# Two-layer hybrid encoder with neighbourhood attention, RG-LRU and convolutional feed-forward

A Trainium2 kernel in Tile, and a series of changes to it. Each change is traced through the code, then its result is given.

Activations are held transposed, with features on the 128 partitions and 512 tokens along the free dimension, and every weight-matrix product runs as three TensorE matmuls on high and low float32r parts of both operands. Weights stream in as 1024-column chunks in the order of `weight_plan`; `chunk` asserts that order while loads and splits run ahead of use. Per layer the kernel runs the input projection, the recurrent branch as VectorE scans, eight attention heads on four query blocks each, the output projection and the gated feed-forward. Each PSUM tile fills one 2 KiB bank and is read out by VectorE or ScalarE into tagged SBUF tiles. The framework derives the semaphores from tile accesses, and a slot passes to the next tile of its tag when the earlier tile's readers are done.

## The reference

~~~python
import math
import jax, jax.numpy as jnp
from jax import lax
import numpy as np
D_MODEL = 1024
BATCH = 1
SEQ = 512
DEPTH = 2
GRID_W = 64
D_MIX = D_MODEL
N_ATT_HEADS = 8
HEAD_DIM = 64
D_ATT = N_ATT_HEADS * HEAD_DIM
D_LRU = D_MIX - D_ATT
N_LRU_BLOCKS = 8
LRU_BLOCK = D_LRU // N_LRU_BLOCKS
WIN_H_MAX = 8
WIN_W = 16
CONV_LRU = 4
LRU_PAD = (2, 1)
LRU_C = 8.0
D_FF = 3 * D_MODEL
CONV_FFN = 3
D_IN = 3 * D_ATT + 2 * D_LRU
EPS = 1e-6
kernel_name = "hymba_natten_rglru_convffn_encoder"
def rmsnorm(x, g):
    xf = x.astype(jnp.float32)
    y = xf * lax.rsqrt(jnp.mean(xf * xf, axis=-1, keepdims=True) + EPS)
    return (y * g.astype(jnp.float32)).astype(x.dtype)
def depthwise_conv(x, w, b, pad):
    c = x.shape[-1]
    y = lax.conv_general_dilated(
        x, w[:, None, :].astype(x.dtype), window_strides=(1,), padding=[pad],
        dimension_numbers=("NWC", "WIO", "NWC"), feature_group_count=c)
    return y + b.astype(x.dtype)
def neighbourhood_attention(q, k, v, rel_bias):
    bsz, s, h, dh = q.shape
    rows = s // GRID_W
    kh = min(WIN_H_MAX, rows)
    qg = q.reshape(bsz, rows, GRID_W, h, dh)
    kg = k.reshape(bsz, rows, GRID_W, h, dh)
    vg = v.reshape(bsz, rows, GRID_W, h, dh)
    col = jnp.arange(GRID_W)
    col_start = jnp.clip(col - WIN_W // 2, 0, GRID_W - WIN_W)
    key_cols = col_start[:, None] + jnp.arange(WIN_W)[None, :]
    dc = key_cols - col[:, None] + (WIN_W - 1)
    scale = dh ** -0.5
    def row_block(args):
        r, q_row = args
        row_start = jnp.clip(r - kh // 2, 0, rows - kh)
        k_band = lax.dynamic_slice_in_dim(kg, row_start, kh, axis=1)
        v_band = lax.dynamic_slice_in_dim(vg, row_start, kh, axis=1)
        k_win = k_band[:, :, key_cols]
        v_win = v_band[:, :, key_cols]
        sc = jnp.einsum("bqhd,biqjhd->bhqij", q_row, k_win,
                        preferred_element_type=jnp.float32) * scale
        dr = row_start + jnp.arange(kh) - r + (WIN_H_MAX - 1)
        bias = rel_bias[:, dr[None, :, None], dc[:, None, :]]
        sc = sc + bias.astype(jnp.float32)[None]
        p = jax.nn.softmax(sc.reshape(bsz, h, GRID_W, kh * WIN_W), axis=-1)
        p = p.reshape(bsz, h, GRID_W, kh, WIN_W).astype(v.dtype)
        return jnp.einsum("bhqij,biqjhd->bqhd", p, v_win)
    out = lax.map(row_block, (jnp.arange(rows), jnp.moveaxis(qg, 1, 0)))
    return jnp.moveaxis(out, 0, 1).reshape(bsz, s, h * dh)
def linear_scan(a, u, reverse):
    def combine(left, right):
        a_l, u_l = left
        a_r, u_r = right
        return a_l * a_r, a_r * u_l + u_r
    _, hs = lax.associative_scan(combine, (a, u), reverse=reverse, axis=1)
    return hs
def rg_lru(x, w_gate, b_gate, lam, reverse):
    bsz, s, _ = x.shape
    xb = x.reshape(bsz, s, N_LRU_BLOCKS, LRU_BLOCK)
    g = jnp.einsum("bsnc,gncd->gbsnd", xb, w_gate).reshape(2, bsz, s, D_LRU)
    g = g.astype(jnp.float32) + b_gate.astype(jnp.float32)[:, None, None, :]
    r_gate = jax.nn.sigmoid(g[0])
    i_gate = jax.nn.sigmoid(g[1])
    log_a = -LRU_C * r_gate * jax.nn.softplus(-lam.astype(jnp.float32))
    a = jnp.exp(log_a)
    u = jnp.sqrt(-jnp.expm1(2.0 * log_a)) * (i_gate * x.astype(jnp.float32))
    return linear_scan(a, u, reverse).astype(x.dtype)
def setup_inputs(seed: int = 0) -> dict:
    key = jax.random.key(seed)
    ks = jax.random.split(key, 20)
    f32 = jnp.float32
    nrm = lambda k, shape, s: jax.random.normal(k, shape, f32) * s
    a_c = jax.random.uniform(ks[8], (DEPTH, 2, D_LRU), f32, 0.9, 0.999)
    a0 = a_c ** (1.0 / LRU_C)
    lru_lam = jnp.log(a0) - jnp.log1p(-a0)
    return {
        "x": nrm(ks[0], (BATCH, SEQ, D_MODEL), 1.0),
        "g_mix": 1.0 + nrm(ks[1], (DEPTH, D_MODEL), 0.02),
        "w_in": nrm(ks[2], (DEPTH, D_MODEL, D_IN), D_MODEL ** -0.5),
        "rel_bias": nrm(ks[3], (DEPTH, N_ATT_HEADS, 2 * WIN_H_MAX - 1, 2 * WIN_W - 1), 0.5),
        "conv_lru_w": nrm(ks[4], (DEPTH, CONV_LRU, D_LRU), CONV_LRU ** -0.5),
        "conv_lru_b": nrm(ks[5], (DEPTH, D_LRU), 0.01),
        "lru_w": nrm(ks[6], (DEPTH, 2, 2, N_LRU_BLOCKS, LRU_BLOCK, LRU_BLOCK), LRU_BLOCK ** -0.5),
        "lru_b": nrm(ks[7], (DEPTH, 2, 2, D_LRU), 0.1),
        "lru_lam": lru_lam,
        "g_att": 1.0 + nrm(ks[9], (DEPTH, D_ATT), 0.02),
        "g_rec": 1.0 + nrm(ks[10], (DEPTH, D_LRU), 0.02),
        "w_out": nrm(ks[11], (DEPTH, D_MIX, D_MODEL), (2.0 * D_MIX) ** -0.5),
        "g_ffn": 1.0 + nrm(ks[12], (DEPTH, D_MODEL), 0.02),
        "w_up": nrm(ks[13], (DEPTH, D_MODEL, 2 * D_FF), D_MODEL ** -0.5),
        "conv_ffn_w": nrm(ks[14], (DEPTH, CONV_FFN, D_FF), CONV_FFN ** -0.5),
        "conv_ffn_b": nrm(ks[15], (DEPTH, D_FF), 0.01),
        "w_down": nrm(ks[16], (DEPTH, D_FF, D_MODEL), (2.0 * D_FF) ** -0.5),
        "g_final": 1.0 + nrm(ks[17], (D_MODEL,), 0.02),
    }
def reference(x, g_mix, w_in, rel_bias, conv_lru_w, conv_lru_b, lru_w, lru_b, lru_lam,
              g_att, g_rec, w_out, g_ffn, w_up, conv_ffn_w, conv_ffn_b, w_down, g_final):
    bsz, s, _ = x.shape
    for l in range(DEPTH):
        h = rmsnorm(x, g_mix[l])
        z = h @ w_in[l]
        q, k, v, x_rec, gate = jnp.split(
            z, [D_ATT, 2 * D_ATT, 3 * D_ATT, 3 * D_ATT + D_LRU], axis=-1)
        att = neighbourhood_attention(
            q.reshape(bsz, s, N_ATT_HEADS, HEAD_DIM),
            k.reshape(bsz, s, N_ATT_HEADS, HEAD_DIM),
            v.reshape(bsz, s, N_ATT_HEADS, HEAD_DIM), rel_bias[l])
        xc = depthwise_conv(x_rec, conv_lru_w[l], conv_lru_b[l], LRU_PAD)
        rec_f = rg_lru(xc, lru_w[l, 0], lru_b[l, 0], lru_lam[l, 0], reverse=False)
        rec_b = rg_lru(xc, lru_w[l, 1], lru_b[l, 1], lru_lam[l, 1], reverse=True)
        rec = (rec_f + rec_b) * jax.nn.gelu(gate, approximate=True)
        mixed = jnp.concatenate([rmsnorm(att, g_att[l]), rmsnorm(rec, g_rec[l])], axis=-1)
        x = x + mixed @ w_out[l]
        h = rmsnorm(x, g_ffn[l])
        u = h @ w_up[l]
        u_act, u_lin = jnp.split(u, 2, axis=-1)
        u_act = depthwise_conv(u_act, conv_ffn_w[l], conv_ffn_b[l], (1, 1))
        x = x + (jax.nn.gelu(u_act, approximate=True) * u_lin) @ w_down[l]
    return rmsnorm(x, g_final)
_drawn_inputs = setup_inputs
def setup_inputs(seed=0):
    import zlib
    import numpy as np
    out = dict(_drawn_inputs(seed))
    spreads = {}
    factors = {'g_att': 4.346, 'g_rec': 4.649, 'g_ffn': 4.16, 'conv_ffn_b': 8.0, 'g_final': 2.866}
    for name, (base, spread) in spreads.items():
        noise = np.random.default_rng([zlib.crc32(name.encode()), seed]).standard_normal(out[name].shape)
        drawn = base * np.exp(spread * noise) if base else spread * noise
        out[name] = __import__('jax').numpy.asarray(drawn.astype(out[name].dtype))
    for name, factor in factors.items():
        out[name] = (out[name] * factor).astype(out[name].dtype)
    return out
~~~

## The kernel

This version passes the check below.

~~~python
import math
from contextlib import ExitStack
import concourse.bass as bass
import concourse.tile as tile
from concourse import mybir
from concourse.masks import make_identity
from concourse._compat import with_exitstack
F32 = mybir.dt.float32
F32R = mybir.dt.float32r
AF = mybir.ActivationFunctionType
ALU = mybir.AluOpType
P = 128
D = 1024
T = 512
L = 2
H = 8
GW = 64
ROWS = T // GW
ND = D // P
DFF = 3 * D
NJ = DFF // P
DA = 512
NA = DA // P
EPS = 1e-6
MASKED = -1e30
HALF = NJ // 2
BLOCKS = [(0, 24, 0), (8, 32, 192), (24, 32, 192), (40, 24, 448)]
NBIAS = 640
def weight_plan():
    plan = []
    for l in range(L):
        def pairs(w, k0, nk, ms):
            for k in range(k0, k0 + nk, 2):
                plan.append((w, l, [(k + a, m) for a in range(2) for m in ms]))
        def column(w, m):
            plan.append((w, l, [(k, m) for k in range(8)]))
        pairs("w_in", 0, 8, [12, 13, 14, 15])
        for i in range(4):
            column("w_in", i)
            column("w_in", 4 + i)
            if i < 2:
                plan.append(("gate", l, [(2 * i + a, dg) for a in range(2) for dg in range(4)]))
        for i in range(8, 12):
            column("w_in", i)
        for i in range(16, 20):
            column("w_in", i)
        pairs("w_out", 0, 8, [0, 1, 2, 3])
        for m in range(4, 8):
            column("w_out", m)
        for hf in range(2):
            j0 = hf * HALF
            for j in range(j0, j0 + HALF):
                if j == 0:
                    pairs("w_up", 0, 8, [0, NJ, 1, NJ + 1])
                elif j > 1:
                    column("w_up", j)
                    column("w_up", NJ + j)
            pairs("w_down", j0, HALF, [0, 1, 2, 3])
            seq = [(j0 + k, m) for m in range(4, 8) for k in range(HALF)]
            for i in range(0, len(seq), 8):
                plan.append(("w_down", l, seq[i:i + 8]))
    return plan
COLS = {}
NCOLS = 0
for _l in range(L):
    for _n, _k in (("g_mix", 8), ("g_att", 4), ("g_rec", 4), ("g_ffn", 8), ("conv_lru_w", 16),
                   ("conv_lru_b", 4), ("conv_ffn_w", 72), ("conv_ffn_b", 24)):
        COLS[_n, _l] = NCOLS
        NCOLS += _k
for _n, _k in (("lru_b", 32), ("lru_lam", 16), ("g_final", 8)):
    COLS[_n] = NCOLS
    NCOLS += _k
@with_exitstack
def encoder(ctx: ExitStack, tc: tile.TileContext, x_d, w_d, cols_d, bias_d, out_d):
    nc = tc.nc
    plan = weight_plan()
    def pool(name, bufs, space=None):
        kw = {"space": space} if space is not None else {}
        return ctx.enter_context(tc.tile_pool(name=name, bufs=bufs, **kw))
    const = pool("const", 1)
    p_x = pool("p_x", 1)
    p_xg = pool("p_xg", 16)
    p_h = pool("p_h", 24)
    p_fb = pool("p_fb", 4)
    p_w4 = pool("p_w4", 1)
    p_t = pool("p_t", 12)
    p_r = pool("p_r", 3)
    p_s = pool("p_s", 8)
    p_raw = pool("p_raw", 4)
    p_hi = pool("p_hi", 4)
    p_lo = pool("p_lo", 4)
    p_b = pool("p_b", 2)
    PS = bass.MemoryType.PSUM
    ps_mm = pool("ps_mm", 3, PS)
    ps_s = pool("ps_s", 2, PS)
    ps_pt = pool("ps_pt", 2, PS)
    ps_o = pool("ps_o", 1, PS)
    def big(pl, tag, name, dt=F32):
        return pl.tile([P, T], dt, tag=tag, name=name)
    def psum(pl, name):
        return pl.tile([P, T], F32, tag="ps", name=name)
    def group_banks(which, name):
        if which == 0:
            return [psum(pl, f"{name}{i}") for i, pl in enumerate((ps_s, ps_s, ps_pt, ps_pt))]
        return [psum(pl, f"{name}{i}") for i, pl in enumerate((ps_mm, ps_mm, ps_mm, ps_o))]
    def f32(ap):
        return ap.bitcast(F32)
    def urgent(i=1):
        return tc.high_priority(offset=150) if i else ExitStack()
    raws, halves = {}, {}
    state = {"load": 0, "split": 0, "use": 0}
    AHEAD_LOAD, AHEAD_SPLIT = 6, 3
    def load_to(n):
        while state["load"] < min(n, len(plan)):
            i = state["load"]
            raws[i] = p_raw.tile([P, 1024], F32, tag="raw", name=f"raw{i}")
            nc.sync.dma_start(raws[i], w_d[i])
            state["load"] += 1
    def split_to(n):
        while state["split"] < min(n, len(plan)):
            i = state["split"]
            load_to(i + 1)
            raw = raws.pop(i)
            hi = p_hi.tile([P, 1024], F32R, tag="hi", name=f"hi{i}")
            lo = p_lo.tile([P, 1024], F32R, tag="lo", name=f"lo{i}")
            with urgent(i):
                nc.scalar.activation(hi, raw, AF.Copy)
                nc.vector.tensor_tensor(out=lo, in0=raw, in1=f32(hi), op=ALU.subtract)
            halves[i] = (hi, lo)
            state["split"] += 1
    def chunk(w, l, first):
        i = state["use"]
        assert plan[i][0] == w and plan[i][1] == l and plan[i][2][0] == first, (plan[i], w, l, first)
        split_to(i + 1 + AHEAD_SPLIT)
        load_to(i + 1 + AHEAD_LOAD)
        state["use"] += 1
        return halves.pop(i)
    def blk(c, i):
        return c[0][:, i * P:(i + 1) * P], c[1][:, i * P:(i + 1) * P]
    def mm3(ps, a, b, start, stop):
        nc.tensor.matmul(ps, a[0], b[0], start=start, stop=False)
        nc.tensor.matmul(ps, a[0], b[1], start=False, stop=False)
        nc.tensor.matmul(ps, a[1], b[0], start=False, stop=stop)
    def gemm_group(banks, w, l, k0, nk, ms, rhs, before_last=None):
        for k in range(0, nk, 2):
            if k == nk - 2 and before_last:
                before_last()
            rs = [rhs(k + a) for a in range(2)]
            c = chunk(w, l, (k0 + k, ms[0]))
            for a in range(2):
                for i in range(4):
                    mm3(banks[i], blk(c, 4 * a + i), rs[a], k + a == 0, k + a == nk - 1)
    def gemm_column(ps, w, l, m, rhs):
        c = chunk(w, l, (0, m))
        for k in range(8):
            mm3(ps, blk(c, k), rhs[k], k == 0, k == 7)
    cols = const.tile([P, NCOLS], F32, name="cols")
    x = []
    for k in range(ND):
        x.append(p_x.tile([P, T], F32, tag=f"x{k}", name=f"x{k}"))
    nc.scalar.dma_start(cols, cols_d)
    for k in range(ND):
        nc.sync.dma_start(x[k], x_d[k])
        if k % 2 == 0:
            load_to(k // 2 + 1)
    def col(name, i, l=None):
        o = COLS[name if l is None else (name, l)] + i
        return cols[:, o:o + 1]
    ones = const.tile([P, P], F32, name="ones")
    nc.gpsimd.memset(ones, 1.0)
    eps = const.tile([P, 1], F32, name="eps")
    nc.gpsimd.memset(eps, EPS)
    expo = const.tile([P, 4], F32, name="expo")
    nc.gpsimd.memset(expo, -0.5)
    ident = const.tile([P, P], F32, name="ident")
    make_identity(nc, ident)
    NL = 16
    lam = cols[:, COLS["lru_lam"]:COLS["lru_lam"] + NL]
    sp = const.tile([P, NL], F32, name="sp")
    spn = const.tile([P, NL], F32, name="spn")
    half_b = const.tile([P, 32], F32, name="half_b")
    def prepare_decay():
        e = const.tile([P, NL], F32, name="sp_e")
        s = const.tile([P, NL], F32, name="sp_s")
        s2 = const.tile([P, NL], F32, name="sp_s2")
        q = const.tile([P, NL], F32, name="sp_q")
        y = const.tile([P, NL], F32, name="sp_y")
        nc.vector.tensor_scalar(out=y, in0=lam, scalar1=-1.0, scalar2=None, op0=ALU.mult)
        nc.vector.tensor_tensor(out=s, in0=y, in1=lam, op=ALU.max)
        nc.scalar.activation(e, s, AF.Exp, scale=-1.0)
        nc.vector.tensor_scalar(out=s2, in0=e, scalar1=2.0, scalar2=None, op0=ALU.add)
        nc.vector.reciprocal(q, s2)
        nc.vector.tensor_tensor(out=s, in0=e, in1=q, op=ALU.mult)
        nc.vector.tensor_tensor(out=s2, in0=s, in1=s, op=ALU.mult)
        nc.vector.tensor_scalar(out=q, in0=s2, scalar1=1.0 / 17, scalar2=1.0 / 15, op0=ALU.mult, op1=ALU.add)
        for n in (13, 11, 9, 7, 5, 3, 1):
            nc.vector.tensor_tensor(out=q, in0=q, in1=s2, op=ALU.mult)
            nc.vector.tensor_scalar(out=q, in0=q, scalar1=1.0 / n, scalar2=None, op0=ALU.add)
        nc.vector.scalar_tensor_tensor(out=s, in0=s, scalar=2.0, in1=q, op0=ALU.mult, op1=ALU.mult)
        nc.vector.scalar_tensor_tensor(out=s, in0=y, scalar=0.0, in1=s, op0=ALU.max, op1=ALU.add)
        nc.vector.tensor_scalar(out=sp, in0=s, scalar1=4.0, scalar2=None, op0=ALU.mult)
        nc.vector.tensor_scalar(out=spn, in0=s, scalar1=-4.0, scalar2=None, op0=ALU.mult)
        nc.vector.tensor_scalar(out=half_b, in0=cols[:, COLS["lru_b"]:COLS["lru_b"] + 32],
                                scalar1=0.5, scalar2=None, op0=ALU.mult)
    def scaled_split(pl, tag, src, g, name):
        hi = big(pl, tag, name + "h", F32R)
        lo = big(pl, tag, name + "l", F32R)
        nc.scalar.activation(hi, src, AF.Copy, scale=g)
        nc.vector.scalar_tensor_tensor(out=lo, in0=src, scalar=g, in1=f32(hi), op0=ALU.mult, op1=ALU.subtract)
        return hi, lo
    def plain_split(pl, tag, src, name):
        hi = big(pl, tag, name + "h", F32R)
        lo = big(pl, tag, name + "l", F32R)
        nc.scalar.activation(hi, src, AF.Copy)
        nc.vector.tensor_tensor(out=lo, in0=src, in1=f32(hi), op=ALU.subtract)
        return hi, lo
    class Stats:
        def __init__(self, name):
            self.name = name
            self.acc = None
        def add(self, src):
            if self.acc is None:
                self.acc = big(p_r, "acc", self.name + "_acc")
                nc.scalar.activation(self.acc, src, AF.Square)
            else:
                sq = big(p_t, "t", self.name + "_sq")
                nc.scalar.activation(sq, src, AF.Square)
                nc.vector.tensor_tensor(out=self.acc, in0=self.acc, in1=sq, op=ALU.add)
        def columns(self, n):
            ps = psum(ps_mm, self.name + "_cps")
            for s in range(4):
                nc.tensor.matmul(ps[:, s:s + 1], self.acc[:, s * P:(s + 1) * P], ones[:, 0:1], start=True, stop=True)
            self.ms = p_s.tile([P, 4], F32, tag="ms", name=self.name + "_ms")
            nc.vector.tensor_scalar(out=self.ms, in0=ps[:, 0:4], scalar1=1.0 / n, scalar2=EPS,
                                    op0=ALU.mult, op1=ALU.add)
            self.r = p_s.tile([P, 4], F32, tag="rr", name=self.name + "_r")
            nc.gpsimd.tensor_tensor(out=self.r, in0=self.ms, in1=expo, op=ALU.pow)
            return self.r
        def rows(self, c):
            dg = big(p_t, "t", self.name + "_dg")
            for s in range(4):
                nc.vector.tensor_scalar(out=dg[:, s * P:(s + 1) * P], in0=ident, scalar1=c[:, s:s + 1], scalar2=None,
                                        op0=ALU.mult)
            ps = psum(ps_mm, self.name + "_rps")
            nc.tensor.matmul(ps, ones, dg, start=True, stop=True)
            r = big(p_r, "rb", self.name + "_rb")
            nc.scalar.activation(r, ps, AF.Copy)
            return r
        def rb(self, n):
            return self.rows(self.columns(n))
    def by_column(ap):
        return ap.rearrange("p (c r) -> p r c", r=ROWS)
    def by_row(ap):
        return ap.rearrange("p (r c) -> p r c", r=ROWS)
    class Scaled:
        def __init__(self, which, l):
            self.which, self.l = which, l
            self.st = Stats(f"{which}{l}")
            self.parts = {}
        def split(self, k):
            if k not in self.parts:
                self.parts[k] = scaled_split(p_xg, "xg", x[k], col(self.which, k, self.l),
                                             f"xg_{self.which}{self.l}_{k}")
            return self.parts[k]
        def ready(self, k):
            self.split(k)
            self.st.add(x[k])
    def layer(l, xn):
        xr_ps = group_banks(0, f"xr{l}_")
        rb = None
        def mix_norm():
            nonlocal rb
            if l == 0:
                for k in range(ND):
                    xn.ready(k)
            rb = xn.st.rb(D)
        gemm_group(xr_ps, "w_in", l, 0, 8, [12, 13, 14, 15], xn.split, mix_norm)
        xg = [xn.split(k) for k in range(ND)]
        if l == 0:
            prepare_decay()
        xc, xcs = [], []
        for t in range(4):
            xr = big(p_t, "t", f"xrs{l}_{t}")
            nc.vector.tensor_tensor(out=xr, in0=xr_ps[t], in1=rb, op=ALU.mult)
            c = big(p_h, "h", f"xc{l}_{t}")
            w = [col("conv_lru_w", 4 * k + t, l) for k in range(4)]
            nc.vector.tensor_scalar(out=c, in0=xr, scalar1=w[2], scalar2=col("conv_lru_b", t, l),
                                    op0=ALU.mult, op1=ALU.add)
            for dst, src, k in (((2, T), (0, T - 2), 0), ((1, T), (0, T - 1), 1), ((0, T - 1), (1, T), 3)):
                nc.vector.scalar_tensor_tensor(out=c[:, dst[0]:dst[1]], in0=xr[:, src[0]:src[1]], scalar=w[k],
                                               in1=c[:, dst[0]:dst[1]], op0=ALU.mult, op1=ALU.add)
            xc.append(c)
            xcs.append(plain_split(p_h, "h", c, f"xcs{l}_{t}"))
        fb = [None] * 4
        def lru_gates(t0, c):
            work = []
            four = p_w4.tile([P, 4 * T], F32, tag="w4", name=f"w4{l}{t0}")
            for t in (t0, t0 + 1):
                for d in range(2):
                    th_g = []
                    for g in range(2):
                        ps = psum(ps_mm, f"gp{l}{t}{d}{g}")
                        mm3(ps, blk(c, 4 * (t - t0) + 2 * d + g), xcs[t], True, True)
                        o = big(p_t, "t", f"gt{l}{t}{d}{g}") if g else four[:, len(work) * T:(len(work) + 1) * T]
                        i = ((l * 2 + d) * 2 + g) * 4 + t
                        nc.scalar.activation(o, ps, AF.Tanh, scale=0.5, bias=half_b[:, i:i + 1])
                        th_g.append(o)
                    tr, ti = th_g
                    i = (l * 2 + d) * 4 + t
                    a = big(p_t, "t", f"a{l}{t}{d}")
                    nc.scalar.activation(a, tr, AF.Exp, scale=spn[:, i:i + 1], bias=spn[:, i:i + 1])
                    nc.scalar.activation(tr, tr, AF.Tanh, scale=sp[:, i:i + 1], bias=sp[:, i:i + 1])
                    a2 = big(p_t, "t", f"a2{l}{t}{d}")
                    nc.scalar.activation(a2, a, AF.Square)
                    nc.vector.scalar_tensor_tensor(out=tr, in0=a2, scalar=1.0, in1=tr, op0=ALU.add, op1=ALU.mult)
                    nc.vector.scalar_tensor_tensor(out=ti, in0=ti, scalar=1.0, in1=xc[t], op0=ALU.add, op1=ALU.mult)
                    work.append((t, d, a, tr, ti))
            nc.scalar.activation(four, four, AF.Sqrt, scale=0.25)
            for t, d, a, w, ti in work:
                nc.vector.tensor_tensor(out=ti, in0=ti, in1=w, op=ALU.mult)
                if d == 0:
                    fb[t] = big(p_fb, "fb", f"fb{l}{t}")
                    nc.vector.tensor_tensor_scan(out=fb[t], data0=a, data1=ti, initial=0.0,
                                                 op0=ALU.mult, op1=ALU.add)
                else:
                    nc.vector.tensor_tensor_scan(out=w[:, ::-1], data0=a[:, ::-1], data1=ti[:, ::-1], initial=0.0,
                                                 op0=ALU.mult, op1=ALU.add)
                    nc.vector.tensor_tensor(out=fb[t], in0=fb[t], in1=w, op=ALU.add)
        q, k_ = [], []
        for i in range(4):
            for m, dst, nm in ((i, q, "q"), (4 + i, k_, "k")):
                ps = psum(ps_s if m < 4 else ps_pt, f"{nm}ps{l}{i}")
                gemm_column(ps, "w_in", l, m, xg)
                o = big(p_h, "h", f"{nm}{l}{i}")
                with urgent():
                    nc.vector.scalar_tensor_tensor(out=by_column(o), in0=by_row(ps), scalar=0.125 if m < 4 else 1.0,
                                                   in1=by_row(rb), op0=ALU.mult, op1=ALU.mult)
                dst.append(o)
            if i < 2:
                c = chunk("gate", l, (2 * i, 0))
                lru_gates(2 * i, c)
        vt = []
        for i in range(4):
            ps = psum(ps_s if i % 2 else ps_pt, f"vps{l}{i}")
            gemm_column(ps, "w_in", l, 8 + i, xg)
            o = big(p_h, "h", f"vt{l}{i}")
            with urgent():
                for src, dst, n in ((0, 8, 56), (56, 0, 8)):
                    nc.vector.tensor_tensor(out=by_column(o)[:, :, dst:dst + n], in0=by_row(ps)[:, :, src:src + n],
                                            in1=by_row(rb)[:, :, src:src + n], op=ALU.mult)
            vt.append(o)
        v, ve = [], []
        for s in range(4):
            ps = psum(ps_s if s % 2 else ps_pt, f"vtp{l}{s}")
            for i in range(4):
                nc.tensor.transpose(ps[:, i * P:(i + 1) * P], vt[i][:, s * P:(s + 1) * P], ident)
            if s:
                o = big(p_h, "h", f"v{l}{s}")
                nc.scalar.activation(o, ps, AF.Copy)
                v.append(o)
            else:
                for g in (1, 0):
                    o = big(p_h, "h", f"ve{l}{g}")
                    nc.vector.tensor_copy(o[0:64], ps[64 * g:64 * g + 64])
                    ve.append(o)
        rec_stats = Stats(f"rec{l}")
        att_stats = Stats(f"att{l}")
        recs = [None] * 4
        atts = [None] * 4
        def gate_tile(t):
            ps = psum(ps_mm, f"gate{l}{t}")
            gemm_column(ps, "w_in", l, 16 + t, xg)
            z = big(p_t, "t", f"z{l}{t}")
            nc.vector.tensor_tensor(out=z, in0=ps, in1=rb, op=ALU.mult)
            s = big(p_t, "t", f"zs{l}{t}")
            nc.scalar.activation(s, z, AF.Square)
            nc.vector.tensor_scalar(out=s, in0=s, scalar1=0.044715, scalar2=1.0, op0=ALU.mult, op1=ALU.add)
            nc.vector.tensor_tensor(out=s, in0=s, in1=z, op=ALU.mult)
            nc.scalar.activation(s, s, AF.Tanh, scale=math.sqrt(2.0 / math.pi))
            nc.vector.scalar_tensor_tensor(out=z, in0=s, scalar=1.0, in1=z, op0=ALU.add, op1=ALU.mult)
            nc.vector.scalar_tensor_tensor(out=fb[t], in0=fb[t], scalar=0.5, in1=z, op0=ALU.mult, op1=ALU.mult)
            rec_stats.add(fb[t])
        def finish_rec():
            f = p_s.tile([P, 4], F32, tag="f", name=f"f{l}")
            nc.vector.tensor_tensor(out=f, in0=att_stats.ms, in1=att_stats.r, op=ALU.mult)
            nc.vector.tensor_tensor(out=f, in0=f, in1=rec_stats.r, op=ALU.mult)
            rr = rec_stats.rows(f)
            for t in range(4):
                nc.vector.scalar_tensor_tensor(out=fb[t], in0=fb[t], scalar=col("g_rec", t, l), in1=rr,
                                               op0=ALU.mult, op1=ALU.mult)
                recs[t] = plain_split(p_xg, "xg", fb[t], f"rec{l}{t}")
        o_ps = [None]
        def scores(h):
            p0 = 64 * (h % 2)
            bt = p_b.tile([P, NBIAS], F32, tag="bias", name=f"bias{l}{h}")
            nc.sync.dma_start(bt, bias_d[l, h])
            qt = q[h // 2][p0:p0 + 64, :]
            kt = k_[h // 2][p0:p0 + 64, :]
            pr = [None] * 4
            mx = p_s.tile([P, 4], F32, tag="mx", name=f"mx{l}{h}")
            sm = p_s.tile([P, 4], F32, tag="sm", name=f"sm{l}{h}")
            for pair in ((1, 2), (0, 3)):
                ps = psum(ps_s, f"s{l}{h}{pair[0]}")
                st_ = big(p_t, "t", f"p{l}{h}{pair[0]}")
                for n, b in enumerate(pair):
                    kc0, w, bo = BLOCKS[b]
                    nk = ROWS * w
                    reg = ps[:, n * 256:n * 256 + nk]
                    nc.tensor.matmul(reg, qt[:, b * P:(b + 1) * P], kt[:, ROWS * kc0:ROWS * (kc0 + w)],
                                     start=True, stop=True)
                    s = st_[:, n * 256:n * 256 + nk]
                    nc.vector.tensor_tensor_reduce(out=s, in0=reg, in1=bt[:, bo:bo + nk], scale=1.0, scalar=-3e38,
                                                   op0=ALU.add, op1=ALU.max, accum_out=mx[:, b:b + 1])
                    pr[b] = s
            nc.vector.tensor_scalar(out=mx, in0=mx, scalar1=-1.0, scalar2=None, op0=ALU.mult)
            for b in (1, 2, 0, 3):
                nc.scalar.activation(pr[b], pr[b], AF.Exp, bias=mx[:, b:b + 1], accum_out=sm[:, b:b + 1])
            nc.vector.reciprocal(sm, sm)
            for b in (1, 2, 0, 3):
                nc.vector.tensor_scalar(out=pr[b], in0=pr[b], scalar1=sm[:, b:b + 1], scalar2=None, op0=ALU.mult)
            return pr
        def values(h, pr):
            p0 = 64 * (h % 2)
            ch = slice(64 * h, 64 * h + 64)
            pt1 = psum(ps_pt, f"pt1{l}{h}")
            for n, (b, c0) in enumerate(((1, 0), (1, 16), (2, 0), (2, 16))):
                nc.tensor.transpose(pt1[:, n * P:(n + 1) * P], pr[b][:, 8 * c0:8 * c0 + P], ident)
            t1 = big(p_t, "t", f"pt1s{l}{h}")
            nc.scalar.activation(t1, pt1, AF.Copy)
            pt2 = psum(ps_pt, f"pt2{l}{h}")
            for n, (b, c0, w) in enumerate(((0, 8, 16), (3, 0, 16), (0, 0, 8), (3, 16, 8))):
                nc.tensor.transpose(pt2[:8 * w, n * P:(n + 1) * P], pr[b][:, 8 * c0:8 * (c0 + w)], ident)
            t2 = big(p_t, "t", f"pt2s{l}{h}")
            nc.vector.tensor_copy(t2[:, 0:256], pt2[:, 0:256])
            nc.scalar.activation(t2[0:64, 256:512], pt2[0:64, 256:512], AF.Copy)
            if h % 2 == 0:
                o_ps[0] = psum(ps_o, f"o{l}{h}")
            o = o_ps[0]
            def pv(b, terms):
                for n, (vt, pt) in enumerate(terms):
                    nc.tensor.matmul(o[p0:p0 + 64, b * P:(b + 1) * P], vt, pt, start=n == 0, stop=n == 1)
            pv(1, ((v[0][:, ch], t1[:, 0:P]), (v[1][:, ch], t1[:, P:2 * P])))
            pv(2, ((v[1][:, ch], t1[:, 2 * P:3 * P]), (v[2][:, ch], t1[:, 3 * P:4 * P])))
            pv(0, ((v[0][:, ch], t2[:, 0:P]), (ve[0][0:64, ch], t2[0:64, 2 * P:3 * P])))
            pv(3, ((v[2][:, ch], t2[:, P:2 * P]), (ve[1][0:64, ch], t2[0:64, 3 * P:4 * P])))
            if h % 2:
                i = h // 2
                hi = big(p_h, "h", f"atth{l}{i}", F32R)
                lo = big(p_h, "h", f"attl{l}{i}", F32R)
                g = col("g_att", i, l)
                at = big(p_t, "t", f"att{l}{i}")
                nc.vector.tensor_copy(by_row(at), by_column(o))
                nc.scalar.activation(hi, at, AF.Copy, scale=g)
                nc.vector.scalar_tensor_tensor(out=lo, in0=at, scalar=g, in1=f32(hi), op0=ALU.mult, op1=ALU.subtract)
                atts[i] = (hi, lo)
                att_stats.add(at)
        pr = {0: scores(0)}
        gate_tile(0)
        pr[1] = scores(1)
        for h in range(H):
            if h + 2 < H:
                pr[h + 2] = scores(h + 2)
            values(h, pr.pop(h))
            if h < 3:
                gate_tile(h + 1)
            if h == 4:
                rec_stats.columns(DA)
        ra = None
        def att_norm():
            nonlocal ra
            att_stats.columns(DA)
            finish_rec()
            ra = att_stats.rows(att_stats.r)
        def add_scaled(m, ps, r, nm):
            u = big(p_t, "t", nm)
            nc.vector.tensor_tensor(out=u, in0=ps, in1=r, op=ALU.mult)
            nc.vector.tensor_tensor(out=x[m], in0=x[m], in1=u, op=ALU.add)
        banks = group_banks(0, f"oa{l}")
        for k in range(0, 8, 2):
            if k == 2:
                att_norm()
            rs = atts if k < 4 else recs
            c = chunk("w_out", l, (k, 0))
            for a in range(2):
                for i in range(4):
                    mm3(banks[i], blk(c, 4 * a + i), rs[(k + a) % 4], k + a == 0, k + a == 7)
        xn2 = Scaled("g_ffn", l)
        for m in range(4):
            add_scaled(m, banks[m], ra, f"oas{l}{m}")
            xn2.ready(m)
        for m in range(4, 8):
            ps = psum(ps_mm, f"ob{l}{m}")
            gemm_column(ps, "w_out", l, m, atts + recs)
            add_scaled(m, ps, ra, f"oas{l}{m}")
            xn2.ready(m)
        rbf = [None]
        hs = {}
        def mlp_tile(j, pa, pl_):
            ua = big(p_t, "t", f"ua{l}{j}")
            nc.vector.tensor_tensor(out=ua, in0=pa, in1=rbf[0], op=ALU.mult)
            c = big(p_t, "t", f"uc{l}{j}")
            w = [col("conv_ffn_w", NJ * k + j, l) for k in range(3)]
            nc.vector.tensor_scalar(out=c, in0=ua, scalar1=w[1], scalar2=None, op0=ALU.mult)
            nc.vector.scalar_tensor_tensor(out=c[:, 1:], in0=ua[:, :T - 1], scalar=w[0], in1=c[:, 1:],
                                           op0=ALU.mult, op1=ALU.add)
            nc.vector.scalar_tensor_tensor(out=c[:, :T - 1], in0=ua[:, 1:], scalar=w[2], in1=c[:, :T - 1],
                                           op0=ALU.mult, op1=ALU.add)
            nc.scalar.activation(c, c, AF.Gelu_apprx_tanh, bias=col("conv_ffn_b", j, l))
            nc.vector.tensor_tensor(out=c, in0=pl_, in1=c, op=ALU.mult)
            hs[j] = plain_split(p_h, "h", c, f"h{l}_{j}")
        def ffn_norm():
            rbf[0] = xn2.st.rb(D)
        xn_next = Scaled("g_mix", l + 1)
        for hf in range(2):
            j0 = hf * HALF
            for j in range(j0, j0 + HALF):
                if j == 0:
                    banks = group_banks(0, f"up{l}")
                    gemm_group(banks, "w_up", l, 0, 8, [0, NJ, 1, NJ + 1], xn2.split, ffn_norm)
                    xg2 = [xn2.split(k) for k in range(ND)]
                    mlp_tile(0, banks[0], banks[1])
                    mlp_tile(1, banks[2], banks[3])
                elif j > 1:
                    pa = psum(ps_mm, f"pa{l}{j}")
                    gemm_column(pa, "w_up", l, j, xg2)
                    pl_ = psum(ps_s if j % 2 else ps_pt, f"pl{l}{j}")
                    gemm_column(pl_, "w_up", l, NJ + j, xg2)
                    mlp_tile(j, pa, pl_)
            def summed(m, ps):
                add_scaled(m, ps, rbf[0], f"dns{l}{hf}{m}")
                if hf == 1:
                    if l + 1 < L:
                        xn_next.ready(m)
                    else:
                        xn_next.st.add(x[m])
            banks = group_banks(0, f"dn{l}{hf}")
            gemm_group(banks, "w_down", l, j0, HALF, [0, 1, 2, 3], lambda k: hs[j0 + k])
            for m in range(4):
                summed(m, banks[m])
            n = 0
            for m in range(4, 8):
                ps = psum(ps_mm, f"dn{l}{hf}{m}")
                for k in range(HALF):
                    if n % 8 == 0:
                        c = chunk("w_down", l, (j0 + k, m))
                    mm3(ps, blk(c, n % 8), hs[j0 + k], k == 0, k == HALF - 1)
                    n += 1
                summed(m, ps)
        return xn_next
    xn = Scaled("g_mix", 0)
    for l in range(L):
        xn = layer(l, xn)
    rf = xn.st.rb(D)
    for k in range(ND):
        o = big(p_t, "t", f"out{k}")
        nc.vector.scalar_tensor_tensor(out=o, in0=x[k], scalar=col("g_final", k), in1=rf, op0=ALU.mult, op1=ALU.mult)
        (nc.sync if k % 2 else nc.scalar).dma_start(out_d[k], o)
def lay_out(inputs):
    import numpy as np
    a = {k: np.asarray(v) for k, v in inputs.items()}
    x_t = np.ascontiguousarray(a["x"][0].T).reshape(ND, P, T)
    blocks = {}
    for n in ("w_in", "w_out", "w_up", "w_down"):
        w = a[n]
        blocks[n] = w.reshape(L, w.shape[1] // P, P, w.shape[2] // P, P).transpose(0, 1, 3, 2, 4)
    gate = np.zeros((L, 4, 4, P, P), np.float32)
    for s in range(2):
        for d in range(2):
            for g in range(2):
                gate[:, :, 2 * d + g, 64 * s:64 * s + 64, 64 * s:64 * s + 64] = a["lru_w"][:, d, g, s::2]
    blocks["gate"] = gate
    plan = weight_plan()
    w_s = np.empty((len(plan), P, 8, P), np.float32)
    for i, (n, l, bs) in enumerate(plan):
        for b, (k, m) in enumerate(bs):
            w_s[i, :, b] = blocks[n][l, k, m]
    w_s = w_s.reshape(len(plan), P, 8 * P)
    cols = np.zeros((P, NCOLS), np.float32)
    def put(o, v):
        v = v.reshape(-1, P)
        cols[:, o:o + v.shape[0]] = v.T
    for l in range(L):
        for n in ("g_mix", "g_att", "g_rec", "g_ffn", "conv_lru_w", "conv_lru_b", "conv_ffn_w", "conv_ffn_b"):
            put(COLS[n, l], a[n][l])
    for n in ("lru_b", "lru_lam", "g_final"):
        put(COLS[n], a[n])
    rel = a["rel_bias"]
    bias = np.full((L, H, 16, ROWS, NBIAS), MASKED, np.float32)
    for q0, (kc0, w, bo) in ((0, BLOCKS[0]), (16, BLOCKS[1]), (48, BLOCKS[3])):
        part = bias[..., bo:bo + ROWS * w].reshape(L, H, 16, ROWS, w, ROWS)
        for qr in range(ROWS):
            for c in range(16):
                qc = q0 + c
                s = min(max(qc - 8, 0), GW - 16)
                win = rel[:, :, 7 - qr:15 - qr, s - qc + 15:s - qc + 31]
                part[:, :, c, qr, s - kc0:s - kc0 + 16, :] = win.transpose(0, 1, 3, 2)
        bias[..., bo:bo + ROWS * w] = part.reshape(L, H, 16, ROWS, ROWS * w)
    bias = bias.reshape(L, H, P, NBIAS)
    return {"in_x": x_t, "in_w": w_s, "in_cols": cols, "in_bias": bias}
def kernel(**inputs):
    import numpy as np
    import concourse.bacc as bacc
    from concourse.bass_utils import run_bass_kernel_spmd
    nc = bacc.Bacc("TRN2", target_bir_lowering=False, num_devices=1)
    arrays = lay_out(inputs)
    args = [nc.dram_tensor(n, v.shape, mybir.dt.from_np(v.dtype), kind="ExternalInput").ap()
            for n, v in arrays.items()]
    args.append(nc.dram_tensor("out_y", (ND, P, T), F32, kind="ExternalOutput").ap())
    with tile.TileContext(nc) as tc:
        encoder(tc, *args)
    r = run_bass_kernel_spmd(nc, [arrays], core_ids=[0])
    y = r.results[0]["out_y"].reshape(D, T)
    return np.ascontiguousarray(y.T).reshape(1, T, D)
~~~

## The check

Each version is built for the chip and then run in the instruction-level simulator with its race detector on. The run must end, and the outputs must be finite and agree with the reference within bounds. A version can fail by a data race (a PSUM bank conflict among them), a semaphore race, a deadlock, NaN or inf, wrong values, a read of memory that it has not written, or a refusal by the build. The simulator fills memory that was never written with NaN and refuses most reads of bytes that still belong to an earlier tile. Tile gives a tile its slot at its first write; tiles of one tag take their slots in the order in which the code first writes them, while other ready work may be reordered; a deadlock over slots is found when the kernel is built.

## Change 1, to the kernel above

~~~diff
--- before.py
+++ after.py
@@ -26,6 +26,7 @@
 HALF = NJ // 2
 BLOCKS = [(0, 24, 0), (8, 32, 192), (24, 32, 192), (40, 24, 448)]
 NBIAS = 640
+MIX_ORDER = (8, 16, 9, 17, 18, 10, 19, 11)
 def weight_plan():
     plan = []
     for l in range(L):
@@ -40,9 +41,7 @@
             column("w_in", 4 + i)
             if i < 2:
                 plan.append(("gate", l, [(2 * i + a, dg) for a in range(2) for dg in range(4)]))
-        for i in range(8, 12):
-            column("w_in", i)
-        for i in range(16, 20):
+        for i in MIX_ORDER:
             column("w_in", i)
         pairs("w_out", 0, 8, [0, 1, 2, 3])
         for m in range(4, 8):
@@ -217,7 +216,7 @@
     class Stats:
         def __init__(self, name):
             self.name = name
-            self.acc = None
+            self.acc = self.ms = self.r = None
         def add(self, src):
             if self.acc is None:
                 self.acc = big(p_r, "acc", self.name + "_acc")
@@ -339,30 +338,20 @@
             if i < 2:
                 c = chunk("gate", l, (2 * i, 0))
                 lru_gates(2 * i, c)
-        vt = []
-        for i in range(4):
-            ps = psum(ps_s if i % 2 else ps_pt, f"vps{l}{i}")
+        v = [None] * 4
+        def value_tile(i):
+            ps = psum(ps_mm, f"vps{l}{i}")
             gemm_column(ps, "w_in", l, 8 + i, xg)
             o = big(p_h, "h", f"vt{l}{i}")
             with urgent():
                 for src, dst, n in ((0, 8, 56), (56, 0, 8)):
                     nc.vector.tensor_tensor(out=by_column(o)[:, :, dst:dst + n], in0=by_row(ps)[:, :, src:src + n],
                                             in1=by_row(rb)[:, :, src:src + n], op=ALU.mult)
-            vt.append(o)
-        v, ve = [], []
-        for s in range(4):
-            ps = psum(ps_s if s % 2 else ps_pt, f"vtp{l}{s}")
-            for i in range(4):
-                nc.tensor.transpose(ps[:, i * P:(i + 1) * P], vt[i][:, s * P:(s + 1) * P], ident)
-            if s:
-                o = big(p_h, "h", f"v{l}{s}")
-                nc.scalar.activation(o, ps, AF.Copy)
-                v.append(o)
-            else:
-                for g in (1, 0):
-                    o = big(p_h, "h", f"ve{l}{g}")
-                    nc.vector.tensor_copy(o[0:64], ps[64 * g:64 * g + 64])
-                    ve.append(o)
+            tp = psum(ps_mm, f"vtp{l}{i}")
+            for s in range(4):
+                nc.tensor.transpose(tp[:, s * P:(s + 1) * P], o[:, s * P:(s + 1) * P], ident)
+            v[i] = big(p_h, "h", f"v{l}{i}")
+            nc.scalar.activation(v[i], tp, AF.Copy)
         rec_stats = Stats(f"rec{l}")
         att_stats = Stats(f"att{l}")
         recs = [None] * 4
@@ -408,6 +397,10 @@
                     reg = ps[:, n * 256:n * 256 + nk]
                     nc.tensor.matmul(reg, qt[:, b * P:(b + 1) * P], kt[:, ROWS * kc0:ROWS * (kc0 + w)],
                                      start=True, stop=True)
+                for n, b in enumerate(pair):
+                    kc0, w, bo = BLOCKS[b]
+                    nk = ROWS * w
+                    reg = ps[:, n * 256:n * 256 + nk]
                     s = st_[:, n * 256:n * 256 + nk]
                     nc.vector.tensor_tensor_reduce(out=s, in0=reg, in1=bt[:, bo:bo + nk], scale=1.0, scalar=-3e38,
                                                    op0=ALU.add, op1=ALU.max, accum_out=mx[:, b:b + 1])
@@ -421,7 +414,7 @@
             return pr
         def values(h, pr):
             p0 = 64 * (h % 2)
-            ch = slice(64 * h, 64 * h + 64)
+            vh = [v[h // 2][:, s * P + p0:s * P + p0 + 64] for s in range(4)]
             pt1 = psum(ps_pt, f"pt1{l}{h}")
             for n, (b, c0) in enumerate(((1, 0), (1, 16), (2, 0), (2, 16))):
                 nc.tensor.transpose(pt1[:, n * P:(n + 1) * P], pr[b][:, 8 * c0:8 * c0 + P], ident)
@@ -432,17 +425,18 @@
                 nc.tensor.transpose(pt2[:8 * w, n * P:(n + 1) * P], pr[b][:, 8 * c0:8 * (c0 + w)], ident)
             t2 = big(p_t, "t", f"pt2s{l}{h}")
             nc.vector.tensor_copy(t2[:, 0:256], pt2[:, 0:256])
-            nc.scalar.activation(t2[0:64, 256:512], pt2[0:64, 256:512], AF.Copy)
+            nc.scalar.activation(t2[0:64, 256:384], pt2[0:64, 384:512], AF.Copy)
+            nc.scalar.activation(t2[64:128, 256:384], pt2[0:64, 256:384], AF.Copy)
             if h % 2 == 0:
                 o_ps[0] = psum(ps_o, f"o{l}{h}")
             o = o_ps[0]
             def pv(b, terms):
                 for n, (vt, pt) in enumerate(terms):
                     nc.tensor.matmul(o[p0:p0 + 64, b * P:(b + 1) * P], vt, pt, start=n == 0, stop=n == 1)
-            pv(1, ((v[0][:, ch], t1[:, 0:P]), (v[1][:, ch], t1[:, P:2 * P])))
-            pv(2, ((v[1][:, ch], t1[:, 2 * P:3 * P]), (v[2][:, ch], t1[:, 3 * P:4 * P])))
-            pv(0, ((v[0][:, ch], t2[:, 0:P]), (ve[0][0:64, ch], t2[0:64, 2 * P:3 * P])))
-            pv(3, ((v[2][:, ch], t2[:, P:2 * P]), (ve[1][0:64, ch], t2[0:64, 3 * P:4 * P])))
+            pv(1, ((vh[1], t1[:, 0:P]), (vh[2], t1[:, P:2 * P])))
+            pv(2, ((vh[2], t1[:, 2 * P:3 * P]), (vh[3], t1[:, 3 * P:4 * P])))
+            pv(0, ((vh[1], t2[:, 0:P]), (vh[0][64:128], t2[64:128, 2 * P:3 * P])))
+            pv(3, ((vh[3], t2[:, P:2 * P]), (vh[0][0:64], t2[0:64, 2 * P:3 * P])))
             if h % 2:
                 i = h // 2
                 hi = big(p_h, "h", f"atth{l}{i}", F32R)
@@ -454,17 +448,21 @@
                 nc.vector.scalar_tensor_tensor(out=lo, in0=at, scalar=g, in1=f32(hi), op0=ALU.mult, op1=ALU.subtract)
                 atts[i] = (hi, lo)
                 att_stats.add(at)
-        pr = {0: scores(0)}
-        gate_tile(0)
-        pr[1] = scores(1)
+        order = list(MIX_ORDER)
+        def filler():
+            if order:
+                i = order.pop(0)
+                value_tile(i - 8) if i < 16 else gate_tile(i - 16)
+                if 19 not in order and rec_stats.r is None:
+                    rec_stats.columns(DA)
+        pr = {0: scores(0), 1: scores(1)}
+        filler()
+        filler()
         for h in range(H):
             if h + 2 < H:
                 pr[h + 2] = scores(h + 2)
             values(h, pr.pop(h))
-            if h < 3:
-                gate_tile(h + 1)
-            if h == 4:
-                rec_stats.columns(DA)
+            filler()
         ra = None
         def att_norm():
             nonlocal ra
~~~

The change computes each value column and gate column between attention heads in `MIX_ORDER`, stores values per head pair in `v[i]`, and places the two edge blocks' transposed probabilities in separate partition halves of `t2`. Two things are to be checked: whether each edge term in `pv` pairs value rows with the matching probabilities on the same partitions, and whether `MIX_ORDER` yields each `v[h // 2]` before `values(h)` reads it.

The store into `o` shifts columns by 8, so token block 0 holds columns 56 to 63 on partitions 0 to 63 and columns 0 to 7 on 64 to 127. `t2[64:128, 256:384]` receives block 0's columns 0 to 7 and `t2[0:64, 256:384]` block 3's columns 56 to 63. Rows and probabilities match on the same partitions.

`filler` makes `v[0]` before the loop, `v[1]` after head 0, `v[2]` after head 3 and `v[3]` after head 5. Heads 0, 2, 4 and 6 are their first readers, so the order holds.

There remains the bank. For head 0 the edge term of `pv(0)` has its 64-row stationary operand at partition 64, that of `pv(3)` at partition 0. Both write `o[0:64]`, at columns 0 to 127 and 384 to 511 of one 2 KiB bank. The Trainium skill's PSUM page says that writes from different row tiles of one tiling mode into one bank and quadrant collide, and that software must synchronise them. Both stand on the TensorE queue, nothing reads `o` between them, and the full-row matmul between adds no semaphore wait. The two writes race.

Verdict: it fails with a data race.

Result: the version failed with a data race.

~~~text
PsumBankConflict: PSUM bank conflict (core 0): PE WRITE(o00_1060) and the earlier PE WRITE(o00_1060) both use PSUM bank 7, partitions 0-31, and nothing orders them: the earlier instruction is PE instruction #446 and engine PE is only synchronized with PE instructions through #441. PSUM collision: two Tensor Engine matmuls from different row tiles (stationary operands at SBUF partitions 64 and 0, tiling mode 64x64) write the same PSUM bank quadrant (partitions 0-63 and 0-63) without ordering. The PE array runs different row tiles of one tiling mode concurrently; on trn2 this is NRT error 1004 (PSUM_COLLISION) at 4 or more fp32 columns per matmul and silently wrong sums at 1-2 columns. Order the two with a semaphore wait, or put them on different banks. (neuron-cc's scheduler fences such pairs, in a pass concourse does not run; Tile serializes the accesses to each PSUM bank.)
[cut]
~~~

## Change 2, to the kernel above

~~~diff
--- before.py
+++ after.py
@@ -26,6 +26,7 @@
 HALF = NJ // 2
 BLOCKS = [(0, 24, 0), (8, 32, 192), (24, 32, 192), (40, 24, 448)]
 NBIAS = 640
+MIX_ORDER = (8, 16, 9, 17, 18, 10, 19, 11)
 def weight_plan():
     plan = []
     for l in range(L):
@@ -40,9 +41,7 @@
             column("w_in", 4 + i)
             if i < 2:
                 plan.append(("gate", l, [(2 * i + a, dg) for a in range(2) for dg in range(4)]))
-        for i in range(8, 12):
-            column("w_in", i)
-        for i in range(16, 20):
+        for i in MIX_ORDER:
             column("w_in", i)
         pairs("w_out", 0, 8, [0, 1, 2, 3])
         for m in range(4, 8):
@@ -81,6 +80,7 @@
     p_x = pool("p_x", 1)
     p_xg = pool("p_xg", 16)
     p_h = pool("p_h", 24)
+    p_v = pool("p_v", 3)
     p_fb = pool("p_fb", 4)
     p_w4 = pool("p_w4", 1)
     p_t = pool("p_t", 12)
@@ -217,7 +217,7 @@
     class Stats:
         def __init__(self, name):
             self.name = name
-            self.acc = None
+            self.acc = self.ms = self.r = None
         def add(self, src):
             if self.acc is None:
                 self.acc = big(p_r, "acc", self.name + "_acc")
@@ -339,30 +339,23 @@
             if i < 2:
                 c = chunk("gate", l, (2 * i, 0))
                 lru_gates(2 * i, c)
-        vt = []
-        for i in range(4):
-            ps = psum(ps_s if i % 2 else ps_pt, f"vps{l}{i}")
+        v = [None] * 4
+        def value_tile(i):
+            ps = psum(ps_mm, f"vps{l}{i}")
             gemm_column(ps, "w_in", l, 8 + i, xg)
             o = big(p_h, "h", f"vt{l}{i}")
             with urgent():
                 for src, dst, n in ((0, 8, 56), (56, 0, 8)):
                     nc.vector.tensor_tensor(out=by_column(o)[:, :, dst:dst + n], in0=by_row(ps)[:, :, src:src + n],
                                             in1=by_row(rb)[:, :, src:src + n], op=ALU.mult)
-            vt.append(o)
-        v, ve = [], []
-        for s in range(4):
-            ps = psum(ps_s if s % 2 else ps_pt, f"vtp{l}{s}")
-            for i in range(4):
-                nc.tensor.transpose(ps[:, i * P:(i + 1) * P], vt[i][:, s * P:(s + 1) * P], ident)
-            if s:
-                o = big(p_h, "h", f"v{l}{s}")
-                nc.scalar.activation(o, ps, AF.Copy)
-                v.append(o)
-            else:
-                for g in (1, 0):
-                    o = big(p_h, "h", f"ve{l}{g}")
-                    nc.vector.tensor_copy(o[0:64], ps[64 * g:64 * g + 64])
-                    ve.append(o)
+            tp = psum(ps_mm, f"vtp{l}{i}")
+            for s in range(4):
+                nc.tensor.transpose(tp[:, s * P:(s + 1) * P], o[:, s * P:(s + 1) * P], ident)
+            vi = p_v.tile([P, 5 * P], F32, tag="v", name=f"v{l}{i}")
+            nc.scalar.activation(vi[:, 0:3 * P], tp[:, P:4 * P], AF.Copy)
+            nc.vector.tensor_copy(vi[0:64, 3 * P:4 * P], tp[64:128, 0:P])
+            nc.vector.tensor_copy(vi[0:64, 4 * P:5 * P], tp[0:64, 0:P])
+            v[i] = vi
         rec_stats = Stats(f"rec{l}")
         att_stats = Stats(f"att{l}")
         recs = [None] * 4
@@ -408,6 +401,10 @@
                     reg = ps[:, n * 256:n * 256 + nk]
                     nc.tensor.matmul(reg, qt[:, b * P:(b + 1) * P], kt[:, ROWS * kc0:ROWS * (kc0 + w)],
                                      start=True, stop=True)
+                for n, b in enumerate(pair):
+                    kc0, w, bo = BLOCKS[b]
+                    nk = ROWS * w
+                    reg = ps[:, n * 256:n * 256 + nk]
                     s = st_[:, n * 256:n * 256 + nk]
                     nc.vector.tensor_tensor_reduce(out=s, in0=reg, in1=bt[:, bo:bo + nk], scale=1.0, scalar=-3e38,
                                                    op0=ALU.add, op1=ALU.max, accum_out=mx[:, b:b + 1])
@@ -421,7 +418,7 @@
             return pr
         def values(h, pr):
             p0 = 64 * (h % 2)
-            ch = slice(64 * h, 64 * h + 64)
+            vh = [v[h // 2][:, s * P + p0:s * P + p0 + 64] for s in range(5)]
             pt1 = psum(ps_pt, f"pt1{l}{h}")
             for n, (b, c0) in enumerate(((1, 0), (1, 16), (2, 0), (2, 16))):
                 nc.tensor.transpose(pt1[:, n * P:(n + 1) * P], pr[b][:, 8 * c0:8 * c0 + P], ident)
@@ -439,10 +436,10 @@
             def pv(b, terms):
                 for n, (vt, pt) in enumerate(terms):
                     nc.tensor.matmul(o[p0:p0 + 64, b * P:(b + 1) * P], vt, pt, start=n == 0, stop=n == 1)
-            pv(1, ((v[0][:, ch], t1[:, 0:P]), (v[1][:, ch], t1[:, P:2 * P])))
-            pv(2, ((v[1][:, ch], t1[:, 2 * P:3 * P]), (v[2][:, ch], t1[:, 3 * P:4 * P])))
-            pv(0, ((v[0][:, ch], t2[:, 0:P]), (ve[0][0:64, ch], t2[0:64, 2 * P:3 * P])))
-            pv(3, ((v[2][:, ch], t2[:, P:2 * P]), (ve[1][0:64, ch], t2[0:64, 3 * P:4 * P])))
+            pv(1, ((vh[0], t1[:, 0:P]), (vh[1], t1[:, P:2 * P])))
+            pv(2, ((vh[1], t1[:, 2 * P:3 * P]), (vh[2], t1[:, 3 * P:4 * P])))
+            pv(0, ((vh[0], t2[:, 0:P]), (vh[3][0:64], t2[0:64, 2 * P:3 * P])))
+            pv(3, ((vh[2], t2[:, P:2 * P]), (vh[4][0:64], t2[0:64, 3 * P:4 * P])))
             if h % 2:
                 i = h // 2
                 hi = big(p_h, "h", f"atth{l}{i}", F32R)
@@ -454,17 +451,21 @@
                 nc.vector.scalar_tensor_tensor(out=lo, in0=at, scalar=g, in1=f32(hi), op0=ALU.mult, op1=ALU.subtract)
                 atts[i] = (hi, lo)
                 att_stats.add(at)
-        pr = {0: scores(0)}
-        gate_tile(0)
-        pr[1] = scores(1)
+        order = list(MIX_ORDER)
+        def filler():
+            if order:
+                i = order.pop(0)
+                value_tile(i - 8) if i < 16 else gate_tile(i - 16)
+                if 19 not in order and rec_stats.r is None:
+                    rec_stats.columns(DA)
+        pr = {0: scores(0), 1: scores(1)}
+        filler()
+        filler()
         for h in range(H):
             if h + 2 < H:
                 pr[h + 2] = scores(h + 2)
             values(h, pr.pop(h))
-            if h < 3:
-                gate_tile(h + 1)
-            if h == 4:
-                rec_stats.columns(DA)
+            filler()
         ra = None
         def att_norm():
             nonlocal ra
~~~

The change interleaves value and gate columns with the heads in `MIX_ORDER` and keeps each head pair's values, with its edge halves moved to partitions 0 to 63, in a five-block tile of the new pool `p_v`. Two things are to be checked: whether three `p_v` slots serve four value tiles per layer without a blocked wait, and whether all pools, `p_v` included, fit in one SBUF partition.

`v[0]` is read by `values(0)` and `values(1)`, `v[1]` by heads 2 and 3, `v[2]` by heads 4 and 5, `v[3]` by heads 6 and 7. `value_tile(3)` is the fourth user of tag "v" and is issued after `values(5)`, four heads past the last reader of `v[0]`. The next layer's first value tile can take the slot of `v[1]`, last read by `values(3)`. No value tile waits on a later instruction, so three slots suffice.

For SBUF, count KiB per partition. `p_x` takes 16, `p_xg` 32, `p_h` 48, `p_fb` 8, `p_w4` 8 and `p_t` 24. `p_r` has two tags of three 2 KiB tiles, 12. `p_raw`, `p_hi` and `p_lo` take 48. `p_v` adds 3 × 640 × 4 bytes, 7.5. These sum to 203.5.

`p_b`, the last SBUF pool declared, needs 2 × 640 × 4 bytes, 5, which makes 208.5 before `const` (almost 3) and `p_s` are counted. The Trainium skill's SBUF page gives about 208 usable. Less than 5 KiB is left for `p_b`, so the build cannot place it.

Verdict: the build refuses it.

Result: the version was refused by the build.

~~~text
ValueError: Not enough space for pool "p_b" with 5 kb per partition, max_allocated=0 in MemoryType.SB. There was 0.15625 kb per partition left
  Pool allocated at kernel.py:78
  line 611, in kernel: encoder(tc, *args)
~~~

## Change 3, to the kernel above

~~~diff
--- before.py
+++ after.py
@@ -26,6 +26,7 @@
 HALF = NJ // 2
 BLOCKS = [(0, 24, 0), (8, 32, 192), (24, 32, 192), (40, 24, 448)]
 NBIAS = 640
+MIX_ORDER = (8, 16, 9, 17, 18, 10, 19, 11)
 def weight_plan():
     plan = []
     for l in range(L):
@@ -40,9 +41,7 @@
             column("w_in", 4 + i)
             if i < 2:
                 plan.append(("gate", l, [(2 * i + a, dg) for a in range(2) for dg in range(4)]))
-        for i in range(8, 12):
-            column("w_in", i)
-        for i in range(16, 20):
+        for i in MIX_ORDER:
             column("w_in", i)
         pairs("w_out", 0, 8, [0, 1, 2, 3])
         for m in range(4, 8):
@@ -81,6 +80,7 @@
     p_x = pool("p_x", 1)
     p_xg = pool("p_xg", 16)
     p_h = pool("p_h", 24)
+    p_e = pool("p_e", 3)
     p_fb = pool("p_fb", 4)
     p_w4 = pool("p_w4", 1)
     p_t = pool("p_t", 12)
@@ -217,7 +217,7 @@
     class Stats:
         def __init__(self, name):
             self.name = name
-            self.acc = None
+            self.acc = self.ms = self.r = None
         def add(self, src):
             if self.acc is None:
                 self.acc = big(p_r, "acc", self.name + "_acc")
@@ -339,30 +339,22 @@
             if i < 2:
                 c = chunk("gate", l, (2 * i, 0))
                 lru_gates(2 * i, c)
-        vt = []
-        for i in range(4):
-            ps = psum(ps_s if i % 2 else ps_pt, f"vps{l}{i}")
+        v, first = [None] * 4, [None] * 4
+        def value_tile(i):
+            ps = psum(ps_mm, f"vps{l}{i}")
             gemm_column(ps, "w_in", l, 8 + i, xg)
             o = big(p_h, "h", f"vt{l}{i}")
             with urgent():
                 for src, dst, n in ((0, 8, 56), (56, 0, 8)):
                     nc.vector.tensor_tensor(out=by_column(o)[:, :, dst:dst + n], in0=by_row(ps)[:, :, src:src + n],
                                             in1=by_row(rb)[:, :, src:src + n], op=ALU.mult)
-            vt.append(o)
-        v, ve = [], []
-        for s in range(4):
-            ps = psum(ps_s if s % 2 else ps_pt, f"vtp{l}{s}")
-            for i in range(4):
-                nc.tensor.transpose(ps[:, i * P:(i + 1) * P], vt[i][:, s * P:(s + 1) * P], ident)
-            if s:
-                o = big(p_h, "h", f"v{l}{s}")
-                nc.scalar.activation(o, ps, AF.Copy)
-                v.append(o)
-            else:
-                for g in (1, 0):
-                    o = big(p_h, "h", f"ve{l}{g}")
-                    nc.vector.tensor_copy(o[0:64], ps[64 * g:64 * g + 64])
-                    ve.append(o)
+            tp = psum(ps_mm, f"vtp{l}{i}")
+            for s in range(4):
+                nc.tensor.transpose(tp[:, s * P:(s + 1) * P], o[:, s * P:(s + 1) * P], ident)
+            v[i] = big(p_h, "h", f"v{l}{i}")
+            nc.scalar.activation(v[i], tp, AF.Copy)
+            first[i] = p_e.tile([64, P], F32, tag="first", name=f"vf{l}{i}")
+            nc.vector.tensor_copy(first[i], tp[64:P, 0:P])
         rec_stats = Stats(f"rec{l}")
         att_stats = Stats(f"att{l}")
         recs = [None] * 4
@@ -408,6 +400,10 @@
                     reg = ps[:, n * 256:n * 256 + nk]
                     nc.tensor.matmul(reg, qt[:, b * P:(b + 1) * P], kt[:, ROWS * kc0:ROWS * (kc0 + w)],
                                      start=True, stop=True)
+                for n, b in enumerate(pair):
+                    kc0, w, bo = BLOCKS[b]
+                    nk = ROWS * w
+                    reg = ps[:, n * 256:n * 256 + nk]
                     s = st_[:, n * 256:n * 256 + nk]
                     nc.vector.tensor_tensor_reduce(out=s, in0=reg, in1=bt[:, bo:bo + nk], scale=1.0, scalar=-3e38,
                                                    op0=ALU.add, op1=ALU.max, accum_out=mx[:, b:b + 1])
@@ -421,7 +417,7 @@
             return pr
         def values(h, pr):
             p0 = 64 * (h % 2)
-            ch = slice(64 * h, 64 * h + 64)
+            vh = [v[h // 2][:, s * P + p0:s * P + p0 + 64] for s in range(4)]
             pt1 = psum(ps_pt, f"pt1{l}{h}")
             for n, (b, c0) in enumerate(((1, 0), (1, 16), (2, 0), (2, 16))):
                 nc.tensor.transpose(pt1[:, n * P:(n + 1) * P], pr[b][:, 8 * c0:8 * c0 + P], ident)
@@ -439,10 +435,10 @@
             def pv(b, terms):
                 for n, (vt, pt) in enumerate(terms):
                     nc.tensor.matmul(o[p0:p0 + 64, b * P:(b + 1) * P], vt, pt, start=n == 0, stop=n == 1)
-            pv(1, ((v[0][:, ch], t1[:, 0:P]), (v[1][:, ch], t1[:, P:2 * P])))
-            pv(2, ((v[1][:, ch], t1[:, 2 * P:3 * P]), (v[2][:, ch], t1[:, 3 * P:4 * P])))
-            pv(0, ((v[0][:, ch], t2[:, 0:P]), (ve[0][0:64, ch], t2[0:64, 2 * P:3 * P])))
-            pv(3, ((v[2][:, ch], t2[:, P:2 * P]), (ve[1][0:64, ch], t2[0:64, 3 * P:4 * P])))
+            pv(1, ((vh[1], t1[:, 0:P]), (vh[2], t1[:, P:2 * P])))
+            pv(2, ((vh[2], t1[:, 2 * P:3 * P]), (vh[3], t1[:, 3 * P:4 * P])))
+            pv(0, ((vh[1], t2[:, 0:P]), (first[h // 2][:, p0:p0 + 64], t2[0:64, 2 * P:3 * P])))
+            pv(3, ((vh[3], t2[:, P:2 * P]), (vh[0][0:64], t2[0:64, 3 * P:4 * P])))
             if h % 2:
                 i = h // 2
                 hi = big(p_h, "h", f"atth{l}{i}", F32R)
@@ -454,17 +450,21 @@
                 nc.vector.scalar_tensor_tensor(out=lo, in0=at, scalar=g, in1=f32(hi), op0=ALU.mult, op1=ALU.subtract)
                 atts[i] = (hi, lo)
                 att_stats.add(at)
-        pr = {0: scores(0)}
-        gate_tile(0)
-        pr[1] = scores(1)
+        order = list(MIX_ORDER)
+        def filler():
+            if order:
+                i = order.pop(0)
+                value_tile(i - 8) if i < 16 else gate_tile(i - 16)
+                if 19 not in order and rec_stats.r is None:
+                    rec_stats.columns(DA)
+        pr = {0: scores(0), 1: scores(1)}
+        filler()
+        filler()
         for h in range(H):
             if h + 2 < H:
                 pr[h + 2] = scores(h + 2)
             values(h, pr.pop(h))
-            if h < 3:
-                gate_tile(h + 1)
-            if h == 4:
-                rec_stats.columns(DA)
+            filler()
         ra = None
         def att_norm():
             nonlocal ra
~~~

The change interleaves value and gate columns with the heads in `MIX_ORDER`, stores values per head pair in `v[i]`, and copies rows 64 to 127 of the first token block into a `p_e` tile. Two things are to be checked: whether the `p_e` pool fits in SBUF and its three slots serve four `first` tiles per layer, and whether each edge term in `pv` pairs matching value rows and probabilities.

`p_e` takes 3 × 128 × 4 bytes, 1.5 KiB per partition. The large pools sum to 16 + 32 + 48 + 8 + 8 + 24 + 12 + 48 + 5 = 201 KiB; `const` adds almost 3 and `p_s` at most 1.25. The total, under 207, stays below about 208 usable. `first[0]` is last read by `values(1)`, and the fourth tile, `first[3]`, is written in the filler after `values(5)`. The next layer can reuse the slot of `first[1]`, last read by `values(3)`. No `first` tile waits on a later instruction. `weight_plan` and `filler` follow the same tuple, which makes `v[i]` and `first[i]` before heads 0, 2, 4 and 6, and its last gate column is 19, so `rec_stats.columns` runs after all four gate tiles.

The store shifts columns by 8, so token blocks 1, 2 and 3 hold columns 8 to 23, 24 to 39 and 40 to 55. Block 0 holds 56 to 63 on partitions 0 to 63 and 0 to 7 on the rest, which `first[i]` moves to partitions 0 to 63. `pv(0)` pairs `vh[1]` with columns 8 to 23 and `first` with 0 to 7. `pv(3)` pairs `vh[3]` with 40 to 55 and `vh[0][0:64]` with 56 to 63, at `t2[0:64, 3 * P:4 * P]`.

The unchanged ScalarE copy fills both edge regions of `t2`. Both 64-row terms start at partition 0, so they use one row tile.

Verdict: it passes the check.

Result: the version passed the check.
